# Two-layer token mixer with convolution, linear attention, softmax attention and expert lookup

A Trainium2 kernel in raw Bass, and a series of changes to it. Each change is traced through the code, then its result is given.

The kernel runs `DEPTH` = 2 layers over 640 tokens, each layer going through projection, attention, gated linear attention, output projection and expert lookup. The residual `X` has its own SBUF tensor, while most working buffers are column ranges of one arena `A` that later steps reuse. The tensor engine forms products in PSUM, ScalarE and VectorE evacuate and normalise them, GpSimd convolves channel tile 0 while VectorE convolves tile 1, and the sync engine moves weights and stores outputs. Order between engines comes from hand-placed semaphores, which mostly count upward across both layers. `phase_end` drains an engine, adds one to `phase` and waits for `4 * n`, so the four compute engines meet at each step before arena bytes change owner.

## The inputs

The reference program's inputs, by name, type and shape:

~~~text
x_prompt: float32 [1, 128, 1024]
x_sample: float32 [1, 512, 1024]
c: float32 [1, 1024]
cache_k: float32 [1, 2, 128, 2, 64]
cache_v: float32 [1, 2, 128, 2, 64]
state_gla: float32 [1, 2, 2, 4, 64, 64]
c_ctx: float32 [1024]
ada_w: float32 [2, 1024, 6144]
ada_b: float32 [2, 6144]
norm1_g: float32 [2, 1024]
norm2_g: float32 [2, 1024]
w_in: float32 [2, 1024, 2336]
gla_a_w_f: float32 [2, 16, 256]
gla_a_b_f: float32 [2, 256]
gla_a_w_b: float32 [2, 16, 256]
gla_a_b_b: float32 [2, 256]
gla_norm_g: float32 [2, 4, 64]
conv_w: float32 [2, 31, 256]
conv_b: float32 [2, 256]
conv_norm_g: float32 [2, 256]
conv_norm_b: float32 [2, 256]
q_norm_g: float32 [2, 64]
k_norm_g: float32 [2, 64]
w_out: float32 [2, 1024, 1024]
peer_wq: float32 [2, 1024, 1024]
peer_keys: float32 [2, 8, 2, 128, 64]
peer_u: float32 [2, 16384, 1024]
peer_v: float32 [2, 16384, 1024]
~~~

## The kernel

This version passes the check below. Parts that the changes do not touch are left out, as marked.

~~~python
import numpy as np
import concourse.bass as bass
from concourse import mybir
from contextlib import ExitStack
F32 = mybir.dt.float32
U32 = mybir.dt.uint32
BF16 = mybir.dt.bfloat16
ALU = mybir.AluOpType
ACT = mybir.ActivationFunctionType
AX = mybir.AxisListType
P = 128
D = 1024
KT = D // P
DEPTH = 2
N_SAMPLE, N_PROMPT = 512, 128
NTOK = N_SAMPLE + N_PROMPT
NT = NTOK // P
NT_S = N_SAMPLE // P
CHUNK = 64
NCH = NTOK // CHUNK
TAPS = 31
PAD = TAPS // 2
EPS = 1e-6
NCOLS = 2336
GQ0, GK0, GV0, GG0, GA0, CV0, CG0, AQ0, AK0, AV0 = 0, 256, 512, 768, 1024, 1056, 1312, 1568, 2080, 2208
HEADS, TOPK, NKEYS = 8, 16, 128
EXPERTS = NKEYS * NKEYS
WRING = 3
RING = 8
DIAGS = 4
C_ID, C_MEAN, C_ROT, C_DUP, C_MASK, C_COS, C_SIN, C_SCAN, C_IOTA, C_ONE = (
    0, 128, 256, 384, 640, 896, 1408, 1920, 2560, 2576)
C_END = 2578
R_CB, R_CNG, R_CNB, R_GLG, R_ABF, R_ABB, R_QG, R_KG, R_END = 62, 64, 66, 68, 70, 72, 74, 75, 76
def group_of(t):
    return 0 if t < NT_S else 1
def build(nc, x_prompt, x_sample, c, cache_k, cache_v, state_gla, c_ctx, ada_w, ada_b, norm1_g, norm2_g,
# ... lines 38 to 41 left out
    with ctx:
        def sb(name, shape, dt=F32):
            return ctx.enter_context(nc.sbuf_tensor(name, shape, dt))
        def sem(name):
            return ctx.enter_context(nc.semaphore(name))
        CST = sb("constants", [P, C_END])
        X = sb("residual", [P, NT, D])
# ... lines 49 to 90 left out
        A = sb("arena", [P, 37680])
        def at(start, n):
            return A[:, start:start + n]
        def at3(start, a, b):
            return A[:, start:start + a * b].rearrange("p (a b) -> p a b", a=a)
# ... lines 96 to 101 left out
        HT = at3(6144, KT, NTOK)
# ... lines 103 to 105 left out
        SQ = at(19456, NTOK)
        SD = at(20096, NTOK)
        RT = at(20736, N_SAMPLE)
        CK = at(21248, P)
        KC = at(21376, P)
        CV = at3(21504, 2, NTOK)
        CG = at3(22784, 2, NTOK)
        AQ = at3(24064, 4, NTOK)
        gain1 = at(33144, D)
        AK = at(26624, NTOK)
        GA = A[0:32, 27264:27904]
        GK = at3(27904, 2, NTOK)
        GQ = at3(29184, 2, NTOK)
        GG = at3(30464, 2, NTOK)
        UPW = N_SAMPLE + N_PROMPT + 4 * PAD
        UP = at3(31744, 2, UPW)
        VT = at3(33144, NT, 384)
        vec_rows = A[0:R_END, 24064:24192]
        CX = at3(11264, 2, NTOK)
        CVAL = at(12544, P)
        KOUT = at(12672, P)
        MIX = at3(6144, KT, NTOK)
        KTD = at3(16512, 2, 768)
        PR = at3(18432, 2, NTOK)
        PRT = at3(19712, 2, NTOK)
        OTOK = at(20992, 512)
        ST = A[:, 12544:18176].rearrange("p (i s e) -> p i s e", i=4, s=11)
        LA = at3(18176, 4, NTOK)
        KK = at3(20736, 4, NTOK)
        QD = at3(0, 4, NTOK)
        KD = at3(23296, 4, NTOK)
        KKT = A[:, 35064:37624].rearrange("p (i t f) -> p i t f", i=4, t=NT)
        ATM = A[:, 31744:32768].rearrange("p (r h d i) -> p r h d i", r=2, h=2, d=2)
        OG = at3(18176, 2, NTOK)
        OSQ = at3(19456, 2, NTOK)
        OSD = at3(20736, 2, NTOK)
        CSQ = at3(22016, 2, NTOK)
        WOUT = [at3(24576, 4, D), at3(28672, 4, D)]
        TMP = at(34168, D)
        gain2 = at(35192, D)
        xsq = at(11264, D)
        UR = at3(0, RING, D)
        VR = at3(8192, RING, D)
        WQ = at3(16384, KT, D)
        H2 = at3(26624, 2, D)
        H2T = at3(28672, KT, P)
        KRAW = at3(0, HEADS, P)
        QTOK = at(29696, P)
        QT = at(29824, P)
        SCC = at3(29952, 2, NKEYS)
        SC2 = at3(30208, 2, NKEYS)
        CAND = at(30464, 256)
        CAND2 = at(30720, 256)
        OH = at(30976, 512)
        DG = at3(31488, DIAGS, P)
        KEYS = at3(24576, HEADS, 256)
        PS = ctx.enter_context(nc.psum_tensor("ps", [P, 8, 512], F32))
        PSF = PS[:, :, :].rearrange("p b n -> p (b n)")
        def pair(i):
            return PSF[:, 1024 * i:1024 * i + 1024]
        def zp(i):
            return pair((i + 2) % 4)
        S = {n: sem(n) for n in (
            "const_in", "cond_in", "x_in", "adab_in", "gain1_in", "gain2_in", "mod_in", "gate_in", "mod2_in", "vec_in",
            "wv_in", "ck_in", "misc_in", "st_in", "keys_in", "wq_in",
            "cond_ready", "m_ps", "m_row_done", "mod_out",
            "ss_done", "ms_done", "sd_done", "h_ready", "ht_ps", "ht_ready", "vec_ps", "vec_ready", "proj_ps",
            "proj_ev", "vt_ps", "vt_ready", "kc_ps", "kc_ready", "sq_ready", "var_ps", "sd_ready", "n_ready",
            "rot_ps", "rope_done", "kout_ps", "kout_ready", "pad_ready",
            "dup_ps", "dup_ready", "s_ps", "nmax_ready", "p_ready", "pt_ps", "pt_act", "pt_dve", "o_ps", "o_ready",
            "ot_ps", "ot_ready",
            "cx_mean", "cx_cent", "cx_sq", "cx_var", "cx_sd", "cx_ready", "silu_done",
            "z_ps", "abs_done", "ln_done", "b_ready", "ex_done", "el_ready", "qk_ready", "kk_ps", "kk_ready",
            "st_zero", "dS_ps", "st_ready", "a_ps", "atm_ready", "og_ps", "og_sq", "og_var", "og_sd", "og_done",
            "mix_ps", "res_read", "res_done",
            "keys_zero", "keys_ps", "keys_ready", "ss2_done", "ms2_done", "sd2_done", "h2_ready", "h2t_ps", "h2t_ready",
            "q_ps", "q_ready", "qt_ps", "qt_ready", "sc_ps", "sc_now", "sc_taken", "idx_ready", "idxv_ready", "u_free",
            "v_free", "gelu_done", "w_ready", "diag_ready", "acc_done", "acc_out", "y_ready", "zeros_ready",
            "pool_turn", "dve_turn", "act_turn", "pe_turn",
            "out_done", "phase")}
        wide_in = [sem(f"wide_in{i}") for i in range(2)]
# ... lines 187 to 192 left out
        class Steps:
            def __init__(self, eng, which):
                self.eng, self.sem, self.n = eng, step_sem[which], 0
            def do(self, ins):
                self.n += 1
                ins.then_inc(self.sem, 1)
            def after(self, n):
                self.eng.wait_ge(self.sem, n)
            def link(self, ins):
                self.do(ins)
                self.after(self.n)
        PH = 5
        def phase_end(eng, n):
            eng.drain().then_inc(S["phase"], 1)
            eng.wait_ge(S["phase"], 4 * n)
        BLOCKS = ([(CG[:, 0, :], P, CG0), (CV[:, 0, :], P, CV0), (CG[:, 1, :], P, CG0 + P), (CV[:, 1, :], P, CV0 + P)]
                  + [(AK, P, AK0)] + [(AQ[:, j, :], P, AQ0 + P * j) for j in range(4)]
# ... lines 210 to 213 left out
        NB = len(BLOCKS)
        WIDE = 4
        LATE = 48 - 4 * WIDE
        M_EXPERTS = WIDE + LATE
        scratch = nc.dram_tensor("modulation_rows", (DEPTH, 2, 6 * D), F32, kind="Internal").ap()
        UNITS = [(AK, R_KG)] + [(AQ[:, j, :], R_QG) for j in range(4)]
        NU = len(UNITS)
        STEPS = [(t, h) for t in range(NT) for h in range(8)]
        NS = len(STEPS)
        def keys_of(t):
            return (0, NTOK) if t < NT_S else (NTOK, P)
        def vals_of(t):
            return [VT[:, s, 256:384] for s in range(NT_S)] + [CVAL] if t < NT_S else [VT[:, NT_S, 256:384]]
        def updates():
            out = []
            for n in range(9):
                for i in range(4):
                    if i < 2:
                        ch = n if n < 7 else n + 1
                        out.append((i, ch, 10 if ch == 9 else ch + 1))
                    else:
                        ch = 7 - n if n < 7 else 16 - n
                        out.append((i, ch, 10 if ch == 8 else ch - 1))
            return out
        UPD = updates()
        NUPD = len(UPD)
        SEGS = ((0, N_SAMPLE, 0), (N_SAMPLE, N_PROMPT, N_SAMPLE + 2 * PAD))
        N_OUT = 10
        GROUPS = range(2)
        block = ctx.enter_context(nc.Block())
        @block.sync
        def _(sp):
            def load_slab(l, n, c0, slot):
                aw = ada_w[l].rearrange("(p k) n -> p k n", p=P)
                sp.dma_start(ada_slab[slot][:, 0:KT, :], aw[:, :, bass.ds(c0, P)]).then_inc(slab_in[slot], 16)
                sp.dma_start(ada_slab[slot][0:1, KT, :], ada_b[l:l + 1, bass.ds(c0, P)]).then_inc(slab_in[slot], 16)
            def store_rows(l, done, c0):
                sp.wait_ge(S["m_row_done"], done)
                sp.dma_start(scratch[l, :, bass.ds(c0, P)], m_chunk).then_inc(S["mod_out"], 16)
            def load_block(l, b):
                _, w, c0 = BLOCKS[b]
                wi = w_in[l].rearrange("(k p) n -> p k n", p=P)
                sp.dma_start(win[b % WRING][:, :, 0:w], wi[:, :, c0:c0 + w]).then_inc(win_in[b % WRING], 16)
            def load_vectors(l):
                for ct in range(2):
                    sp.dma_start(vec_rows[TAPS * ct:TAPS * ct + TAPS, :],
                                 conv_w[l, :, P * ct:P * ct + P]).then_inc(S["vec_in"], 16)
                for r, v in ((R_CB, conv_b[l]), (R_CNG, conv_norm_g[l]), (R_CNB, conv_norm_b[l]),
                             (R_GLG, gla_norm_g[l].rearrange("h e -> (h e)")), (R_ABF, gla_a_b_f[l]),
# ... lines 263 to 268 left out
                sp.dma_start(CK, cache_k[0, l].rearrange("s h d -> s (h d)")).then_inc(S["ck_in"], 16)
            def load_rows(l, dst, first, rows, name):
                for g in GROUPS:
                    src = scratch[l, g, D * first:D * (first + rows)].rearrange("(r d) -> r d", r=rows)
                    sp.dma_start(dst[:, :, g, :], src.unsqueeze(0).to_broadcast([P, rows, D])).then_inc(S[name], 16)
            def start():
                for g, v in enumerate((c[0], c_ctx)):
# ... lines 276 to 287 left out
                for b in range(WRING):
                    load_block(0, b)
                sp.wait_ge(S["m_row_done"], WIDE)
                sp.dma_start(scratch[0, :, 0:2 * D], m_row).then_inc(S["mod_out"], 16)
                load_vectors(0)
# ... lines 293 to 295 left out
            def project(l):
# ... lines 297 to 299 left out
                else:
                    sp.wait_ge(S["phase"], 4 * PH * l)
                wi = w_in[l].rearrange("(k p) n -> p k n", p=P)
                sp.dma_start(w_v[:, :, 0:256], wi[:, :, GV0:GV0 + 256]).then_inc(S["wv_in"], 16)
                sp.dma_start(w_v[:, :, 256:384], wi[:, :, AV0:AV0 + P]).then_inc(S["wv_in"], 16)
                for b in range(NB):
                    if l == 0:
                        for n in (2 * b, 2 * b + 1):
                            store_rows(0, WIDE + n + 1, 512 * WIDE + P * n)
                            if n + 2 < LATE:
                                load_slab(0, n + 2, 512 * WIDE + P * (n + 2), n % 2)
                    if b + WRING < NB:
                        sp.wait_ge(S["proj_ps"], NB * l + b + 1)
                        load_block(l, b + WRING)
                    if b == 0:
                        sp.wait_ge(S["ht_ps"], NT * l + NT)
                        sp.dma_start(CVAL, cache_v[0, l].rearrange("s h d -> s (h d)")).then_inc(S["misc_in"], 16)
                        sp.wait_ge(S["zeros_ready"], 1)
                        for dr, w in enumerate((gla_a_w_f, gla_a_w_b)):
                            sp.dma_start(gla_w[16 * dr:16 * dr + 16, dr, :], w[l]).then_inc(S["misc_in"], 16)
                sp.wait_ge(S["kout_ready"], l + 1)
                sp.dma_start(new_k[0, l].rearrange("s h d -> s (h d)"), KOUT).then_inc(S["out_done"], 16)
                sp.wait_ge(S["vt_ready"], NT * (l + 1))
                sp.dma_start(new_v[0, l].rearrange("s h d -> s (h d)"), VT[:, NT_S, 256:384]).then_inc(S["out_done"], 16)
                if l == 0:
                    sp.wait_ge(S["mod_out"], 16 * (1 + LATE))
                load_rows(l, MOD1[:, 2:3], 2, 1, "gate_in")
                load_rows(l, MOD2[:, :, :, :], 3, 3, "mod2_in")
            def gla(l):
                sp.wait_ge(S["st_zero"], l + 1)
# ... lines 330 to 335 left out
                for i in range(4):
                    for hb in range(2):
                        q = slice(64 * hb, 64 * hb + 64)
                        sp.dma_start(new_state[0, l, i // 2, 2 * (i % 2) + hb],
                                     ST[q, i, 10, q]).then_inc(S["out_done"], 16)
            def out_project(l):
                sp.wait_ge(S["phase"], 4 * (PH * l + 3))
                wo = w_out[l].rearrange("(k p) n -> p k n", p=P)
                for i in range(2):
                    sp.dma_start(WOUT[i], wo[:, 4 * i:4 * i + 4, :]).then_inc(wout_in[i], 16)
                sp.dma_start(gain2, norm2_g[l:l + 1, :].to_broadcast([P, D])).then_inc(S["gain2_in"], 16)
                for s in range(2):
                    sp.dma_start(KRAW[:, :, 64 * s:64 * s + 64],
                                 peer_keys[l, :, s].rearrange("h k d -> k h d")).then_inc(S["keys_in"], 16)
                sp.wait_ge(S["out_done"], 16 * N_OUT * (l + 1))
                sp.dma_start(WQ, peer_wq[l].rearrange("(k p) n -> p k n", p=P)).then_inc(S["wq_in"], 16)
            def peer(l):
                if l + 1 == DEPTH:
                    return
                sp.wait_ge(S["phase"], 4 * (PH * l + 4))
                for n in range(2):
                    load_slab(l + 1, n, P * n, n)
# ... lines 358 to 376 left out
            for t in range(NT):
                sp.wait_ge(S["y_ready"], NT * (DEPTH - 1) + t + 1)
                dst = y_sample[0, P * t:P * t + P, :] if t < NT_S else y_prompt[0]
                sp.dma_start(dst, X[:, t, :]).then_inc(S["out_done"], 16)
            sp.wait_ge(S["out_done"], 16 * (N_OUT * DEPTH + NT))
        @block.gpsimd
        def _(pool):
            u_rows = peer_u.rearrange("l e d -> (l e) d")
            v_rows = peer_v.rearrange("l e d -> (l e) d")
            pool.memset(gla_w[:, :, :], 0.0)
            pool.memset(zero_l[:, :], 0.0)
            pool.memset(zero_r[:, :], 0.0).then_inc(S["zeros_ready"], 1)
            for l in range(DEPTH):
                if l == 0:
                    pool.wait_ge(S["m_row_done"], WIDE)
                pool.memset(UP[:, :, :], 0.0)
                pool.wait_ge(S["vec_ready"], l + 1)
                pool.wait_ge(S["ht_ps"], NT * l + NT)
                pool.drain().then_inc(S["pad_ready"], 1)
                pool.wait_ge(S["proj_ev"], NB * l + 2)
                for o, n, q in SEGS:
                    pool.tensor_tensor(UP[:, 0, q + PAD:q + PAD + n], CV[:, 0, o:o + n], CG[:, 0, o:o + n], ALU.mult)
                for j in range(TAPS):
                    pool.drain()
                    w = vec[:, j:j + 1]
                    for o, n, q in SEGS:
                        src = UP[:, 0, q + j:q + j + n]
                        if j == 0:
                            pool.tensor_scalar(CX[:, 0, o:o + n], src, w, vec[:, R_CB:R_CB + 1], ALU.mult, ALU.add)
                        else:
                            pool.tensor_scalar(CV[:, 0, o:o + n], src, w, None, ALU.mult)
                    if j:
                        pool.drain()
                        pool.tensor_tensor(CX[:, 0, :], CX[:, 0, :], CV[:, 0, :], ALU.add)
                for n in (1, 2):
                    phase_end(pool, PH * l + n)
                pool.wait_ge(S["out_done"], 16 * (N_OUT * l + 2))
                pool.memset(ST[:, :, :, :], 0.0).then_inc(S["st_zero"], 1)
                for n in (3, 4):
                    phase_end(pool, PH * l + n)
                pool.memset(KEYS[:, :, :], 0.0).then_inc(S["keys_zero"], 1)
                with pool.Fori(0, NT * HEADS) as i:
                    head = NT * HEADS * l + i
                    pool.wait_ge(S["idx_ready"], head + 1)
                    pool.sem_inc(S["pool_turn"], 1)
                    for k in range(TOPK):
# ... lines 423 to 437 left out
        def _(pe):
            def mm(out, lhsT, rhs, start=True, stop=True):
                return pe.matmul(out, lhsT, rhs, start=start, stop=stop)
            def wide(out, lhsT, rhs, start=True, stop=True):
                mm(out[:, 0:512], lhsT, rhs[:, 0:512], start, stop)
                return mm(out[:, 512:NTOK], lhsT, rhs[:, 512:NTOK], start, stop)
            def start():
                pe.wait_ge(S["cond_ready"], 2)
                for n in range(WIDE):
                    pe.wait_ge(wide_in[n % 2], 16 * (n // 2 + 1))
                    if n >= 2:
                        pe.wait_ge(S["m_row_done"], n - 1)
                    for k in range(KT):
                        m = mm(PS[0:2, n % 2, :], cond_s[:, k, :], wide_slab[n % 2][:, k, :], k == 0, k == KT - 1)
                    m.then_inc(S["m_ps"], 1)
                pe.wait_ge(S["m_row_done"], WIDE)
                pe.wait_ge(S["const_in"], 16)
            def mod_block(bank, slot, loads, done):
                pe.wait_ge(slab_in[slot], loads)
                pe.wait_ge(S["m_row_done"], done)
                for k in range(KT):
                    mm(PS[0:2, bank, 0:P], cond_s[:, k, :], ada_slab[slot][:, k, :], k == 0, False)
                mm(PS[0:2, bank, 0:P], CST[0:1, C_ONE:C_ONE + 2], ada_slab[slot][0:1, KT, :], False, True)\
                    .then_inc(S["m_ps"], 1)
            def project(l):
# ... lines 463 to 476 left out
                def variance(u):
                    pe.wait_ge(S["sq_ready"], NU * l + u + 1)
                    if u:
                        pe.wait_ge(S["sd_ready"], NU * l + u)
                    wide(pair(0), mean_mat, SQ).then_inc(S["var_ps"], 1)
                def rotated(u):
                    pe.wait_ge(S["n_ready"], NU * l + u + 1)
                    if u:
                        pe.wait_ge(S["rope_done"], NU * l + u)
                    mm(PS[:, 2, :], rot_mat, UNITS[u][0][:, 0:N_SAMPLE]).then_inc(S["rot_ps"], 1)
                for b, (_, w, _c) in enumerate(BLOCKS):
                    pe.wait_ge(win_in[b % WRING], 16 * (len(range(b % WRING, NB, WRING)) * l + b // WRING + 1))
                    if b >= 2:
                        pe.wait_ge(S["proj_ev"], NB * l + b - 1)
                    for k in range(KT):
                        m = wide(pair(2 + b % 2)[0:w], win[b % WRING][:, k, 0:w], HT[:, k, :], k == 0, k == KT - 1)
# ... lines 493 to 501 left out
                    if b == 13:
                        pe.wait_ge(S["rope_done"], NU * (l + 1))
                        pe.transpose(PS[:, 2, 0:P], AK[:, N_SAMPLE:NTOK], ident).then_inc(S["kout_ps"], 1)
                pe.wait_ge(S["wv_in"], 32 * (l + 1))
                for t in range(NT):
# ... lines 507 to 511 left out
            def attention(l):
                def scores(i):
                    t, h = STEPS[i]
                    if i >= 2:
                        pe.wait_ge(S["p_ready"], NS * l + i - 1)
                    q = slice(64 * (h % 2), 64 * (h % 2) + 64)
                    k0, nk = keys_of(t)
                    for a in range(0, nk, 512):
                        b = min(nk, a + 512)
                        m = mm(pair(i % 2)[:, a:b], AQ[q, h // 2, P * t:P * t + P], KTD[q, h // 4, k0 + a:k0 + b])
                    m.then_inc(S["s_ps"], 1)
                def evacuated(i):
                    pe.wait_ge(S["pt_dve" if i % 2 else "pt_act"], NS // 2 * l + i // 2 + 1)
                def transposes(i):
                    pe.wait_ge(S["p_ready"], NS * l + i + 1)
                    if i >= 1:
                        evacuated(i - 1)
                    for s in range(keys_of(STEPS[i][0])[1] // P):
                        m = pe.transpose(pair(2)[:, P * s:P * s + P], PR[:, i % 2, P * s:P * s + P], ident)
                    m.then_inc(S["pt_ps"], 1)
                def values(i):
                    t, h = STEPS[i]
                    evacuated(i)
                    if h == 0 and t:
                        pe.wait_ge(S["o_ready"], NT * l + t)
                    v = vals_of(t)
                    for s, vt in enumerate(v):
                        m = mm(PS[:, 6, 64 * h:64 * h + 64], PRT[:, i % 2, P * s:P * s + P],
                               vt[:, 64 * (h // 4):64 * (h // 4) + 64], s == 0, s == len(v) - 1)
                    m.then_inc(S["o_ps"], 1)
                def out_transposes(t):
                    pe.wait_ge(S["o_ready"], NT * l + t + 1)
                    if t:
                        pe.wait_ge(S["ot_ready"], NT * l + t)
                    for j in range(4):
                        m = pe.transpose(PS[:, 7, P * j:P * j + P], OTOK[:, P * j:P * j + P], ident)
                    m.then_inc(S["ot_ps"], 1)
                pe.wait_ge(S["kc_ready"], l + 1)
                for kv in range(2):
                    dup = CST[:, C_DUP + P * kv:C_DUP + P * kv + P]
                    o = pair(kv)
                    mm(o[:, 0:512], dup, AK[:, 0:512])
                    mm(o[:, 512:640], dup, KC)
                    mm(o[:, 640:768], dup, AK[:, N_SAMPLE:NTOK]).then_inc(S["dup_ps"], 1)
                pe.wait_ge(S["dup_ready"], 2 * (l + 1))
                pe.wait_ge(S["misc_in"], 48 * (l + 1))
                for i in range(NS + 2):
                    if i < NS:
                        scores(i)
                    if 1 <= i <= NS:
                        transposes(i - 1)
                    if i >= 2:
                        values(i - 2)
                        if STEPS[i - 2][1] == 7:
                            out_transposes(STEPS[i - 2][0])
# ... lines 567 to 620 left out
            def out_project(l):
                for t in range(NT):
                    if t >= 2:
                        pe.wait_ge(S["res_read"], NT * l + t - 1)
                    for k in range(KT):
                        if t == 0 and k % 4 == 0:
                            pe.wait_ge(wout_in[k // 4], 16 * (l + 1))
                        for hf in range(2):
                            m = mm(pair(t % 2)[:, 512 * hf:512 * hf + 512], MIX[:, k, P * t:P * t + P],
                                   WOUT[k // 4][:, k % 4, 512 * hf:512 * hf + 512], k == 0, k == KT - 1)
                    m.then_inc(S["mix_ps"], 1)
# ... lines 632 to 648 left out
            def query_transpose(g):
                pe.wait_ge(S["q_ready"], g + 1)
                pe.transpose(PS[:, 7, 0:P], QTOK, ident).then_inc(S["qt_ps"], 1)
            def key_scores(g, h):
                pe.wait_ge(S["qt_ready"], g + 1)
                mm(PS[:, 4, 0:256], QT, KEYS[:, :, :].rearrange("p h k -> p (h k)")[:, bass.ds(h * 256, 256)])\
                    .then_inc(S["sc_ps"], 1)
# ... lines 656 to 673 left out
            def peer(l):
# ... lines 675 to 688 left out
                if l == 0:
                    pe.wait_ge(S["zeros_ready"], 1)
                    pe.sem_inc(S["v_free"], RING)
                for t in range(NT):
# ... lines 693 to 715 left out
        def _(act):
            st = Steps(act, "act")
            def start():
                act.wait_ge(S["cond_in"], 32)
                for group in GROUPS:
                    act.activation(cond_s[:, :, group], cond[:, group, :], ACT.Silu).then_inc(S["cond_ready"], 1)
                act.wait_ge(S["x_in"], 32)
            def mod_rows(bank, done, stored):
                act.wait_ge(S["m_ps"], done + 1)
                act.wait_ge(S["mod_out"], stored)
                act.activation(m_chunk, PS[0:2, bank, 0:P], ACT.Copy).then_inc(S["m_row_done"], 1)
            def project(l):
                for t in range(NT):
# ... lines 729 to 732 left out
                act.wait_ge(S["vec_ps"], l + 1)
                act.activation(vec[:, :], PS[:, 4, 0:R_END], ACT.Copy).then_inc(S["vec_ready"], 1)
                act.wait_ge(S["kc_ps"], l + 1)
                act.activation(KC, PS[:, 5, 0:P], ACT.Copy).then_inc(S["kc_ready"], 1)
# ... lines 737 to 740 left out
                def square(u):
                    if u:
                        act.wait_ge(S["var_ps"], NU * l + u)
                    act.wait_ge(S["proj_ev"], NB * l + 4 + u + 1)
                    act.activation(SQ, UNITS[u][0], ACT.Square).then_inc(S["sq_ready"], 1)
                def deviation(u):
                    act.wait_ge(S["var_ps"], NU * l + u + 1)
                    if u:
                        act.wait_ge(S["n_ready"], NU * l + u)
                    act.activation(SD, pair(0)[:, 0:NTOK], ACT.Sqrt, bias=eps_c[:, 0:1]).then_inc(S["sd_ready"], 1)
                for b, (dst, w, _c) in enumerate(BLOCKS):
                    if l == 0:
                        mod_rows(3, WIDE + 2 * b, 16 * (2 * b + 1))
                    act.wait_ge(S["proj_ps"], NB * l + b + 1)
                    f = ACT.Sigmoid if b in (0, 2) else ACT.Silu if b >= NB - 2 else ACT.Copy
                    act.activation(dst, pair(2 + b % 2)[0:w, 0:NTOK], f).then_inc(S["proj_ev"], 1)
                    if l == 0:
                        mod_rows(3, WIDE + 2 * b + 1, 16 * (2 * b + 2))
# ... lines 759 to 762 left out
                    if b == 14:
                        act.wait_ge(S["kout_ps"], l + 1)
                        act.activation(KOUT, PS[:, 2, 0:P], ACT.Copy).then_inc(S["kout_ready"], 1)
                for t in range(NT):
                    act.wait_ge(S["vt_ps"], NT * l + t + 1)
                    act.activation(VT[:, t, :], PS[:, t % 2, 0:384], ACT.Copy).then_inc(S["vt_ready"], 1)
            def attention(l):
                def softmax(i):
                    t, h = STEPS[i]
                    act.wait_ge(S["nmax_ready"], NS * l + i + 1)
                    if i >= 2:
                        act.wait_ge(S["pt_ps"], NS * l + i - 1)
                    if h == 0 and t >= 2:
                        act.wait_ge(S["o_ready"], NT * l + t - 1)
                    nk = keys_of(t)[1]
                    act.activation(PR[:, i % 2, 0:nk], pair(i % 2)[:, 0:nk], ACT.Exp, bias=nmax[:, i % 4:i % 4 + 1],
                                   scale=0.125, accum_out=psum_p[:, t % 2, h:h + 1]).then_inc(S["p_ready"], 1)
                def evacuate(i):
                    act.wait_ge(S["pt_ps"], NS * l + i + 1)
                    if i >= 2:
                        act.wait_ge(S["o_ps"], NS * l + i - 1)
                    nk = keys_of(STEPS[i][0])[1]
                    act.activation(PRT[:, i % 2, 0:nk], pair(2)[:, 0:nk], ACT.Copy).then_inc(S["pt_act"], 1)
                def out_evacuate(t):
                    act.wait_ge(S["ot_ps"], NT * l + t + 1)
                    act.activation(MIX[:, 4:8, P * t:P * t + P], PS[:, 7, :].rearrange("p (j n) -> p j n", j=4),
                                   ACT.Copy).then_inc(S["ot_ready"], 1)
                for kv in range(2):
                    act.wait_ge(S["dup_ps"], 2 * l + kv + 1)
                    act.activation(KTD[:, kv, :], pair(kv)[:, 0:768], ACT.Copy).then_inc(S["dup_ready"], 1)
                for i in range(NS + 3):
                    if i < NS:
                        softmax(i)
                    if 1 <= i <= NS and (i - 1) % 2 == 0:
                        evacuate(i - 1)
                    if i >= 3 and STEPS[i - 3][1] == 7:
                        out_evacuate(STEPS[i - 3][0])
            def gla(l):
# ... lines 801 to 819 left out
                for ct in range(2):
                    act.activation(CSQ[:, ct, :], CX[:, ct, :], ACT.Square).then_inc(S["cx_sq"], 1)
                for hp in range(2):
                    act.wait_ge(S["og_ps"], 2 * NT * l + NT * (hp + 1))
                    act.activation(OG[:, hp, :], pair(hp)[:, 0:NTOK], ACT.Copy)
                    act.activation(OSQ[:, hp, :], pair(hp)[:, 0:NTOK], ACT.Square).then_inc(S["og_sq"], 1)
                for ct in range(2):
                    act.wait_ge(S["cx_var"], 2 * l + ct + 1)
                    act.activation(CSQ[:, ct, :], pair(2 + ct)[:, 0:NTOK], ACT.Sqrt, bias=eps_c[:, 0:1])\
                        .then_inc(S["cx_sd"], 1)
                for hp in range(2):
                    act.wait_ge(S["og_var"], 2 * l + hp + 1)
                    act.activation(OSD[:, hp, :], pair(hp)[:, 0:NTOK], ACT.Sqrt, bias=eps_c[:, 0:1])\
                        .then_inc(S["og_sd"], 1)
                for ct in range(2):
                    act.wait_ge(S["cx_ready"], 2 * l + ct + 1)
                    act.activation(MIX[:, 2 + ct, :], CX[:, ct, :], ACT.Silu, bias=vec[:, R_CNB + ct:R_CNB + ct + 1])\
                        .then_inc(S["silu_done"], 1)
            def out_project(l):
                act.wait_ge(S["out_done"], 16 * N_OUT * (l + 1))
                for t in range(NT):
                    act.wait_ge(S["res_done"], NT * l + t + 1)
                    st.link(act.activation(xsq, X[:, t, :], ACT.Square, accum_out=sumsq[:, 1, t:t + 1]))
                act.sem_inc(S["ss2_done"], 1)
                act.wait_ge(S["ms2_done"], l + 1)
                act.activation(rms[:, 0:NT], rstd[:, 0:NT], ACT.Sqrt).then_inc(S["sd2_done"], 1)
            def query_out(g):
                act.wait_ge(S["q_ps"], g + 1)
                act.activation(QTOK, PS[:, 6, 0:P], ACT.Copy).then_inc(S["q_ready"], 1)
            def query_transpose_out(g):
                act.wait_ge(S["qt_ps"], g + 1)
                act.activation(QT, PS[:, 7, 0:P], ACT.Copy).then_inc(S["qt_ready"], 1)
            def scores_out(g):
# ... lines 853 to 855 left out
                act.activation(SCC[:, :, :].rearrange("p a b -> p (a b)"), PS[:, 4, 0:256], ACT.Copy)\
                    .then_inc(S["sc_now"], 1)
            def head_weights(head, ahead, block=None):
                act.wait_ge(S["idx_ready"], head + 1)
                act.activation(gexp[:, :], centred[:, :], ACT.Exp, accum_out=gsum[:, 0:1])
# ... lines 861 to 876 left out
            def tile_out(l, t):
                act.wait_ge(S["h2t_ps"], NT * l + t + 1)
                act.activation(H2T[:, :, :], pair(2).rearrange("p (k n) -> p k n", k=KT), ACT.Copy)\
                    .then_inc(S["h2t_ready"], 1)
# ... lines 881 to 910 left out
        def _(dve):
            st = Steps(dve, "dve")
            tt, stt, ts = dve.tensor_tensor, dve.scalar_tensor_tensor, dve.tensor_scalar
            def start():
                dve.memset(eps_c[:, :], EPS)
                dve.wait_ge(S["adab_in"], 16)
                for n in range(WIDE):
                    dve.wait_ge(S["m_ps"], n + 1)
                    w = slice(512 * n, 512 * n + 512)
                    tt(m_row[:, w], PS[0:2, n % 2, :], ada_bias[:, w], ALU.add).then_inc(S["m_row_done"], 1)
            def scale_gain(mod, gain):
                for g in GROUPS:
                    st.do(stt(mod[:, 1, g, :], mod[:, 1, g, :], 1.0, gain, ALU.add, ALU.mult))
                st.after(st.n)
            def project(l):
                dve.wait_ge(S["ss_done"], l + 1)
                ts(rstd[:, 0:NT], sumsq[:, 0, 0:NT], 1.0 / D, EPS, ALU.mult, ALU.add).then_inc(S["ms_done"], 1)
                dve.wait_ge(S["sd_done"], l + 1)
                st.link(dve.reciprocal(rstd[:, 0:NT], rms[:, 0:NT]))
# ... lines 930 to 932 left out
                for t in range(NT):
# ... lines 934 to 936 left out
                    st.link(stt(hbuf[:, t % 2, :], X[:, t, :], rstd[:, t:t + 1], MOD1[:, 1, g, :], ALU.mult, ALU.mult))
                    tt(hbuf[:, t % 2, :], hbuf[:, t % 2, :], MOD1[:, 0, g, :], ALU.add).then_inc(S["h_ready"], 1)
                for u, (src, g) in enumerate(UNITS):
                    dve.wait_ge(S["sd_ready"], NU * l + u + 1)
                    st.link(dve.reciprocal(SD, SD))
                    stt(src, src, vec[:, g:g + 1], SD, ALU.mult, ALU.mult).then_inc(S["n_ready"], 1)
                    dve.wait_ge(S["rot_ps"], NU * l + u + 1)
                    s5 = src[:, 0:N_SAMPLE]
                    st.do(tt(RT, PS[:, 2, :], sin_t, ALU.mult))
                    st.link(tt(s5, s5, cos_t, ALU.mult))
                    tt(s5, s5, RT, ALU.add).then_inc(S["rope_done"], 1)
                    dve.wait_ge(S["rope_done"], NU * l + u + 1)
                dve.wait_ge(S["pad_ready"], l + 1)
                dve.wait_ge(S["proj_ev"], NB * l + 4)
                for o, n, q in SEGS:
                    st.do(tt(UP[:, 1, q + PAD:q + PAD + n], CV[:, 1, o:o + n], CG[:, 1, o:o + n], ALU.mult))
                for j in range(TAPS):
                    w = vec[:, TAPS + j:TAPS + j + 1]
                    for o, n, q in SEGS:
                        st.after(st.n - 1)
                        src, dst = UP[:, 1, q + j:q + j + n], CX[:, 1, o:o + n]
                        if j == 0:
                            st.do(ts(dst, src, w, vec[:, R_CB + 1:R_CB + 2], ALU.mult, ALU.add))
                        else:
                            st.do(stt(dst, src, w, dst, ALU.mult, ALU.add))
                st.after(st.n)
            def attention(l):
                def maxima(i):
                    t, h = STEPS[i]
                    dve.wait_ge(S["s_ps"], NS * l + i + 1)
                    if i >= 4:
                        dve.wait_ge(S["p_ready"], NS * l + i - 3)
                    st.link(dve.reduce_max(smax[:, i % 4:i % 4 + 1], pair(i % 2)[:, 0:keys_of(t)[1]], AX.X))
                    ts(nmax[:, i % 4:i % 4 + 1], smax[:, i % 4:i % 4 + 1], -0.125, None, ALU.mult)\
                        .then_inc(S["nmax_ready"], 1)
                def evacuate(i):
                    dve.wait_ge(S["pt_ps"], NS * l + i + 1)
                    if i >= 2:
                        dve.wait_ge(S["o_ps"], NS * l + i - 1)
                    nk = keys_of(STEPS[i][0])[1]
                    dve.tensor_copy(PRT[:, i % 2, 0:nk], pair(2)[:, 0:nk]).then_inc(S["pt_dve"], 1)
                def normalise(t):
                    dve.wait_ge(S["o_ps"], NS * l + 8 * t + 8)
                    if t:
                        dve.wait_ge(S["ot_ps"], NT * l + t)
                    st.link(dve.reciprocal(prec[:, :], psum_p[:, t % 2, :]))
                    tt(OTOK.rearrange("p (h e) -> p h e", h=8), PS[:, 6, :].rearrange("p (h e) -> p h e", h=8),
                       prec[:, :].unsqueeze(2).to_broadcast([P, 8, 64]), ALU.mult).then_inc(S["o_ready"], 1)
                for i in range(NS + 2):
                    if i < NS:
                        maxima(i)
                    if 1 <= i <= NS and (i - 1) % 2:
                        evacuate(i - 1)
                    if i >= 2 and STEPS[i - 2][1] == 7:
                        normalise(STEPS[i - 2][0])
            def gla(l):
                for ct in range(2):
                    dve.wait_ge(S["cx_mean"], 2 * l + ct + 1)
                    tt(CX[:, ct, :], CX[:, ct, :], pair(ct)[:, 0:NTOK], ALU.subtract).then_inc(S["cx_cent"], 1)
                for i in range(4):
                    dve.wait_ge(S["abs_done"], 4 * l + i + 1)
# ... lines 998 to 1017 left out
                for i in range(4):
# ... lines 1019 to 1021 left out
                    st.do(tt(KD[:, i, :], GK[:, hp, :], KD[:, i, :], ALU.mult))
                    tt(KK[:, i, :], GK[:, hp, :], KK[:, i, :], ALU.mult).then_inc(S["qk_ready"], 1)
                dve.wait_ge(S["el_ready"], l + 1)
                dve.wait_ge(S["st_in"], 16 * 8 * (l + 1))
# ... lines 1026 to 1042 left out
                for ct in range(2):
                    dve.wait_ge(S["cx_sd"], 2 * l + ct + 1)
                    st.link(dve.reciprocal(CSQ[:, ct, :], CSQ[:, ct, :]))
                    stt(CX[:, ct, :], CX[:, ct, :], vec[:, R_CNG + ct:R_CNG + ct + 1], CSQ[:, ct, :],
                        ALU.mult, ALU.mult).then_inc(S["cx_ready"], 1)
                for hp in range(2):
                    dve.wait_ge(S["og_sd"], 2 * l + hp + 1)
                    st.link(dve.reciprocal(OSD[:, hp, :], OSD[:, hp, :]))
                    st.link(stt(OG[:, hp, :], OG[:, hp, :], vec[:, R_GLG + hp:R_GLG + hp + 1], OSD[:, hp, :],
                                ALU.mult, ALU.mult))
                    tt(MIX[:, hp, :], OG[:, hp, :], GG[:, hp, :], ALU.mult).then_inc(S["og_done"], 1)
            def out_project(l):
                dve.wait_ge(S["gain2_in"], 16 * (l + 1))
                dve.wait_ge(S["mod2_in"], 32 * (l + 1))
                scale_gain(MOD2, gain2)
                dve.wait_ge(S["gate_in"], 32 * (l + 1))
                for t in range(NT):
                    dve.wait_ge(S["mix_ps"], NT * l + t + 1)
                    tt(TMP, pair(t % 2), MOD1[:, 2, group_of(t), :], ALU.mult).then_inc(S["res_read"], 1)
                    dve.wait_ge(S["res_read"], NT * l + t + 1)
                    tt(X[:, t, :], X[:, t, :], TMP, ALU.add).then_inc(S["res_done"], 1)
                    dve.wait_ge(S["res_done"], NT * l + t + 1)
                dve.wait_ge(S["ss2_done"], l + 1)
                ts(rstd[:, 0:NT], sumsq[:, 1, 0:NT], 1.0 / D, EPS, ALU.mult, ALU.add).then_inc(S["ms2_done"], 1)
                dve.wait_ge(S["sd2_done"], l + 1)
                st.link(dve.reciprocal(rstd[:, 0:NT], rms[:, 0:NT]))
            def normed(l, t):
# ... lines 1070 to 1072 left out
                st.link(stt(h, X[:, t, :], rstd[:, t:t + 1], MOD2[:, 1, g, :], ALU.mult, ALU.mult))
                tt(h, h, MOD2[:, 0, g, :], ALU.add).then_inc(S["h2_ready"], 1)
            def top16(vals, inds, src, spare):
                dve.max(vals[:, 0:8], src)
                dve.drain()
# ... lines 1078 to 1083 left out
            def route(l, head):
                dve.wait_ge(S["sc_now"], head + 1)
                dve.sem_inc(S["dve_turn"], 1)
                for s in range(2):
                    top16(top_v[:, s, :], top_i[:, s, :], SCC[:, s, :], SC2[:, s, :])
                dve.drain().then_inc(S["sc_taken"], 1)
                tt(CAND.rearrange("p (a b) -> p a b", a=16), top_v[:, 0, :].unsqueeze(2).to_broadcast([P, 16, 16]),
                   top_v[:, 1, :].unsqueeze(1).to_broadcast([P, 16, 16]), ALU.add)
# ... lines 1092 to 1111 left out
                dve.drain()
                ts(idx_u[:, :], chosen_e[:, :], float(EXPERTS * l), None, ALU.add).then_inc(S["idx_ready"], 1)
            def head_dots(head):
                for k in range(TOPK):
# ... lines 1116 to 1125 left out
                dve.drain()
                stt(w_h[:, :], gelu_h[:, :], grec[:, 0:1], gexp[:, :], ALU.mult, ALU.mult).then_inc(S["w_ready"], 1)
            def residual(l, t):
                dve.wait_ge(S["acc_out"], NT * l + t + 1)
                st.link(tt(TMP, TMP, MOD2[:, 2, group_of(t), :], ALU.mult))
                tt(X[:, t, :], X[:, t, :], TMP, ALU.add).then_inc(S["y_ready"], 1)
# ... lines 1132 to 1179 left out
_INS = ['x_prompt', 'x_sample', 'c', 'cache_k', 'cache_v', 'state_gla', 'c_ctx', 'ada_w', 'ada_b', 'norm1_g',
        'norm2_g', 'w_in', 'gla_a_w_f', 'gla_a_b_f', 'gla_a_w_b', 'gla_a_b_b', 'gla_norm_g', 'conv_w', 'conv_b',
        'conv_norm_g', 'conv_norm_b', 'q_norm_g', 'k_norm_g', 'w_out', 'peer_wq', 'peer_keys', 'peer_u', 'peer_v']
_OUTS = [(1, 128, 1024), (1, 512, 1024), (1, 2, 128, 2, 64), (1, 2, 128, 2, 64), (1, 2, 2, 4, 64, 64)]
def kernel(**inputs):
# ... lines 1185 to 1190 left out
    for name in _INS:
        a = _np.ascontiguousarray(inputs[name])
        arrays[f"in_{name}"] = a
        args.append(nc.dram_tensor(f"in_{name}", a.shape, _mybir.dt.from_np(a.dtype), kind="ExternalInput").ap())
    arrays["in_consts"] = shape_constants()
    args.append(nc.dram_tensor("in_consts", (P, C_END), F32, kind="ExternalInput").ap())
    for i, shape in enumerate(_OUTS):
        args.append(nc.dram_tensor(f"out_{i}", shape, F32, kind="ExternalOutput").ap())
# ... lines 1199 to 1202 left out
~~~

## The check

Each version is built for the chip and then run in the instruction-level simulator with its race detector on. The run must end, and the outputs must be finite and agree with the reference within bounds. A version can fail by a data race (a PSUM bank conflict among them), a semaphore race, a deadlock, NaN or inf, wrong values, a read of memory that it has not written, or a refusal by the build. The simulator fills memory that was never written with NaN and refuses most reads of bytes that still belong to an earlier tile.

## Change 1, to the kernel above

~~~diff
--- before.py
+++ after.py
@@ -171,7 +171,7 @@
             "cond_ready", "m_ps", "m_row_done", "mod_out",
             "ss_done", "ms_done", "sd_done", "h_ready", "ht_ps", "ht_ready", "vec_ps", "vec_ready", "proj_ps",
             "proj_ev", "vt_ps", "vt_ready", "kc_ps", "kc_ready", "sq_ready", "var_ps", "sd_ready", "n_ready",
-            "rot_ps", "rope_done", "kout_ps", "kout_ready", "pad_ready",
+            "rot_ps", "rope_done", "kout_ps", "kout_ready", "conv_done",
             "dup_ps", "dup_ready", "s_ps", "nmax_ready", "p_ready", "pt_ps", "pt_act", "pt_dve", "o_ps", "o_ready",
             "ot_ps", "ot_ready",
             "cx_mean", "cx_cent", "cx_sq", "cx_var", "cx_sd", "cx_ready", "silu_done",
@@ -237,7 +237,6 @@
             return out
         UPD = updates()
         NUPD = len(UPD)
-        SEGS = ((0, N_SAMPLE, 0), (N_SAMPLE, N_PROMPT, N_SAMPLE + 2 * PAD))
         N_OUT = 10
         GROUPS = range(2)
         block = ctx.enter_context(nc.Block())
@@ -392,22 +391,26 @@
                 pool.memset(UP[:, :, :], 0.0)
                 pool.wait_ge(S["vec_ready"], l + 1)
                 pool.wait_ge(S["ht_ps"], NT * l + NT)
-                pool.drain().then_inc(S["pad_ready"], 1)
-                pool.wait_ge(S["proj_ev"], NB * l + 2)
-                for o, n, q in SEGS:
-                    pool.tensor_tensor(UP[:, 0, q + PAD:q + PAD + n], CV[:, 0, o:o + n], CG[:, 0, o:o + n], ALU.mult)
-                for j in range(TAPS):
+                for ct in range(2):
+                    pool.wait_ge(S["proj_ev"], NB * l + 2 * ct + 2)
                     pool.drain()
-                    w = vec[:, j:j + 1]
-                    for o, n, q in SEGS:
-                        src = UP[:, 0, q + j:q + j + n]
-                        if j == 0:
-                            pool.tensor_scalar(CX[:, 0, o:o + n], src, w, vec[:, R_CB:R_CB + 1], ALU.mult, ALU.add)
-                        else:
-                            pool.tensor_scalar(CV[:, 0, o:o + n], src, w, None, ALU.mult)
-                    if j:
+                    segs = ((0, N_SAMPLE, 0), (N_SAMPLE, N_PROMPT, N_SAMPLE + 2 * PAD))
+                    for o, n, q in segs:
+                        pool.tensor_tensor(UP[:, ct, q + PAD:q + PAD + n], CV[:, ct, o:o + n], CG[:, ct, o:o + n],
+                                           ALU.mult)
+                    for j in range(TAPS):
                         pool.drain()
-                        pool.tensor_tensor(CX[:, 0, :], CX[:, 0, :], CV[:, 0, :], ALU.add)
+                        w = vec[:, TAPS * ct + j:TAPS * ct + j + 1]
+                        for o, n, q in segs:
+                            src = UP[:, ct, q + j:q + j + n]
+                            if j == 0:
+                                pool.tensor_scalar(CX[:, ct, o:o + n], src, w, vec[:, R_CB + ct:R_CB + ct + 1],
+                                                   ALU.mult, ALU.add)
+                            else:
+                                pool.tensor_scalar(CV[:, ct, o:o + n], src, w, None, ALU.mult)
+                        if j:
+                            pool.drain()
+                            pool.tensor_tensor(CX[:, ct, :], CX[:, ct, :], CV[:, ct, :], ALU.add)
                 for n in (1, 2):
                     phase_end(pool, PH * l + n)
                 pool.wait_ge(S["out_done"], 16 * (N_OUT * l + 2))
@@ -946,20 +949,6 @@
                     st.link(tt(s5, s5, cos_t, ALU.mult))
                     tt(s5, s5, RT, ALU.add).then_inc(S["rope_done"], 1)
                     dve.wait_ge(S["rope_done"], NU * l + u + 1)
-                dve.wait_ge(S["pad_ready"], l + 1)
-                dve.wait_ge(S["proj_ev"], NB * l + 4)
-                for o, n, q in SEGS:
-                    st.do(tt(UP[:, 1, q + PAD:q + PAD + n], CV[:, 1, o:o + n], CG[:, 1, o:o + n], ALU.mult))
-                for j in range(TAPS):
-                    w = vec[:, TAPS + j:TAPS + j + 1]
-                    for o, n, q in SEGS:
-                        st.after(st.n - 1)
-                        src, dst = UP[:, 1, q + j:q + j + n], CX[:, 1, o:o + n]
-                        if j == 0:
-                            st.do(ts(dst, src, w, vec[:, R_CB + 1:R_CB + 2], ALU.mult, ALU.add))
-                        else:
-                            st.do(stt(dst, src, w, dst, ALU.mult, ALU.add))
-                st.after(st.n)
             def attention(l):
                 def maxima(i):
                     t, h = STEPS[i]
~~~

The change moves the convolution of channel tile 1 from VectorE to GpSimd, where one loop over `ct` handles both tiles, and replaces the `pad_ready` semaphore with `conv_done`. Two things are to be checked: whether `proj_ev` at `NB * l + 2 * ct + 2` implies `CV[:, ct]` and `CG[:, ct]` are written, and whether `CX[:, 1, :]` is complete before `gla` reads it.

`BLOCKS` opens with `CG[:, 0, :]`, `CV[:, 0, :]`, `CG[:, 1, :]`, `CV[:, 1, :]`. ScalarE walks that list and attaches one `proj_ev` increment to each evacuating activation, `NB` per layer. The Trainium skill's page "PSUM — Partial Sum Buffer" makes ScalarE's queue strict FIFO and has such increments fire on completion. Count `NB * l + 2` therefore covers blocks 0 and 1, and `NB * l + 4` covers blocks 2 and 3, the operands of the second product.

For `ct` = 1 the taps are `vec` columns 31 to 61 and the bias is column 63, all behind `vec_ready`. A `pool.drain()` stands between memset, product, scaling and add.

`CX[:, 1, :]` now has GpSimd as its writer. After both tap loops comes `phase_end(pool, PH * l + 1)`, whose increment sits on a drain, so `4 * (PH * l + 1)` cannot be reached earlier. `gla` is the third step: GpSimd clears `ST` for it after step 2, and the sync engine's `out_project` waits for step 3. The convolution is finished by then. The only wait on `pad_ready` left with VectorE's loop, and `conv_done` blocks nobody.

Verdict: it passes the check.

Result: the version passed the check.

## Change 2, on top of change 1

~~~diff
--- before.py
+++ after.py
@@ -839,7 +839,6 @@
                     act.activation(MIX[:, 2 + ct, :], CX[:, ct, :], ACT.Silu, bias=vec[:, R_CNB + ct:R_CNB + ct + 1])\
                         .then_inc(S["silu_done"], 1)
             def out_project(l):
-                act.wait_ge(S["out_done"], 16 * N_OUT * (l + 1))
                 for t in range(NT):
                     act.wait_ge(S["res_done"], NT * l + t + 1)
                     st.link(act.activation(xsq, X[:, t, :], ACT.Square, accum_out=sumsq[:, 1, t:t + 1]))
~~~

The change removes ScalarE's wait on `out_done` at the head of its `out_project`. Two things are to be checked: whether `xsq` shares no bytes with a buffer that an output store may still be reading, and whether every later write over `ST`, `KOUT` and `VT`, including `WQ` and the gathers into `VR`, stays ordered after those stores.

`xsq` is `at(11264, D)`, columns 11264 to 12288. The ten stores of a layer read `KOUT` at 12672 to 12800, `VT[:, NT_S, 256:384]` at 34936 to 35064, and the last slot of each `ST` group, starting at 13824, 15232, 16640 and 18048. None of these meets `xsq`.

GpSimd waits for `out_done` at `16 * (N_OUT * l + 2)` before `st_zero`, and the state stores wait for `st_zero`, so that count means the `KOUT` and `VT` stores are over. The `ST` memset follows on GpSimd, and `TMP` (34168 to 35192) is written in the step after GpSimd's third phase end.

`WQ` (16384 to 24576) covers the slots at 16640 and 18048. Its load follows the sync engine's own wait for `16 * N_OUT * (l + 1)`. `VR` (8192 to 16384) covers the other two. Its gathers stand behind `idx_ready`; the indices come from scores of `QT`, hence from `q_ps`, the product with the query weights `WQ`. `wq_in` alone signals that load, and the version it starts from has no race on it, so the gathers follow all ten stores.

Verdict: it passes the check.

Result: the version passed the check.

## Change 3, on top of change 1

~~~diff
--- before.py
+++ after.py
@@ -313,7 +313,6 @@
                     if b == 0:
                         sp.wait_ge(S["ht_ps"], NT * l + NT)
                         sp.dma_start(CVAL, cache_v[0, l].rearrange("s h d -> s (h d)")).then_inc(S["misc_in"], 16)
-                        sp.wait_ge(S["zeros_ready"], 1)
                         for dr, w in enumerate((gla_a_w_f, gla_a_w_b)):
                             sp.dma_start(gla_w[16 * dr:16 * dr + 16, dr, :], w[l]).then_inc(S["misc_in"], 16)
                 sp.wait_ge(S["kout_ready"], l + 1)
~~~

The change removes the sync engine's wait on `zeros_ready` before it loads the gate weights into `gla_w`. Two things are to be checked: whether another chain of waits orders GpSimd's memset of `gla_w` before those DMA writes, and whether the rows of `gla_w` outside the loaded ones are zero, with the loaded ones intact, when the tensor engine reads them.

GpSimd's stream begins with `pool.memset(gla_w[:, :, :], 0.0)`, then two more memsets, the third carrying the `zeros_ready` increment. After that it waits on `m_row_done`, `vec_ready`, `ht_ps` and `proj_ev`, and it signals nothing more until its first `phase_end`. In layer 0, before that phase end, `zeros_ready` is thus the only way another engine can learn that the memset is done. The sync engine's `phase` wait in `project` is in the `else` branch, for later layers, and the other printed wait on `zeros_ready` is the tensor engine's in `peer`, a later step. The waits printed above the loads, on `m_row_done`, `proj_ps` and `ht_ps`, start from no GpSimd signal, since GpSimd has given none besides `zeros_ready`. The first gate load, `dr` = 0, writes rows 0 to 15 that the memset also writes, with nothing between the two: a data race.

Rows 16 to 31 of plane 0 and 0 to 15 of plane 1 are touched by the memset alone, and GpSimd's first phase drain waits for it, so they are zero by the next step. The loaded rows have no such cover. A memset landing after the DMA erases the weights, and `misc_in` at `48 * (l + 1)` counts only the three loads.

Verdict: it fails with a data race.

Result: the version failed with a data race.

~~~text
RaceCondition: Single-core race (core 0)
WRITE(gla_gate_w) without proper synchronization with prior op WRITE(gla_gate_w) which is Pool instruction #5, but this WRITE is only synchronized with Pool instructions through #4. The current op is SDMA packets on HWDGE queue of SP (qSPDynamicHW) engines 0,1,2,3,4,5,6,7,8,9,10,11,12,13,14,15 (#44 on engine 0).
Prior Instruction I-440 :  PL Memset out=[dt.float32@gla_gate_w_set:[[512, 32], [1, 512]]] mode=Const constant=0 
Current Instruction I-104 :  SP DMACopy out=[dt.float32@gla_gate_w_set:[[512, 16], [1, 256]]] in=[dt.float32@in_gla_a_w_f_set:[[256, 16], [1, 256]]] queue=qSPDynamicHW mode=Copy oob_is_err=True cce_op=AluOpType.bypass single_packet=False ant_dge_precooked=True  update:S[misc_in]+=16
~~~
